# A change to a kernel

A Trainium2 kernel in raw Bass. Each change is traced through the code before it is run; then its result is given, and at the end why.

## The inputs

From the reference program:

~~~python
D_MODEL = 1024
BATCH = 1
SEQ = 128
DEPTH = 1
DEC_BATCH = 1
DEC_SEQ = 256
PAST_LEN = 128
GRID_W = 64
N_MIXERS = 2
N_SSM_LAYERS = (DEPTH + N_MIXERS - 1) // N_MIXERS
N_FNET_LAYERS = DEPTH // N_MIXERS
SSM_WIDTH = D_MODEL
SSM_GROUP = 16
SSM_GROUPS = SSM_WIDTH // SSM_GROUP
STATE_DIM = 64
FNET_GROUPS = 8
FNET_GROUP = D_MODEL // FNET_GROUPS
N_EXPERTS = 16
N_EXPERT_GROUPS = 4
EXPERTS_PER_GROUP = N_EXPERTS // N_EXPERT_GROUPS
TOP_K = 2
D_EXPERT = 1024
N_MOD = 6
EPS = 1e-6
DT_MIN = 1e-3
DT_MAX = 1e-1
kernel_name = "hybrid_s5_fnet_moe_diffusion_step"
_drawn_inputs = setup_inputs
def setup_inputs(seed: int = 0) -> dict:
    key = jax.random.key(seed)
    ks = iter(jax.random.split(key, 40))
    f32 = jnp.float32
    def nrm(shape, scale):
        return scale * jax.random.normal(next(ks), shape, f32)
    st_shape = (DEC_BATCH, N_SSM_LAYERS, 2, SSM_GROUPS, STATE_DIM)
    n_idx = jnp.arange(STATE_DIM, dtype=f32)
    lam_shape = (N_SSM_LAYERS, 2, SSM_GROUPS, STATE_DIM)
    return {
        "x_prompt": nrm((BATCH, SEQ, D_MODEL), 1.0),
        "x_sample": nrm((DEC_BATCH, DEC_SEQ, D_MODEL), 1.0),
        "c": nrm((DEC_BATCH, D_MODEL), 1.0),
        "state_ssm_re": nrm(st_shape, 0.3),
        "state_ssm_im": nrm(st_shape, 0.3),
        "c_ctx": nrm((D_MODEL,), 1.0),
        "norm_mix": 1.0 + nrm((DEPTH, D_MODEL), 0.02),
        "norm_ffn": 1.0 + nrm((DEPTH, D_MODEL), 0.02),
        "w_ada": nrm((DEPTH, D_MODEL, N_MOD * D_MODEL), 0.5 * D_MODEL ** -0.5),
        "b_ada": nrm((DEPTH, N_MOD * D_MODEL), 0.02),
        "ssm_w_in": nrm((N_SSM_LAYERS, D_MODEL, SSM_WIDTH), D_MODEL ** -0.5),
        "ssm_lam_re": -0.5 + nrm(lam_shape, 0.01),
        "ssm_lam_im": jnp.pi * n_idx + nrm(lam_shape, 0.01),
        "ssm_log_dt": jax.random.uniform(next(ks), (N_SSM_LAYERS, 2, SSM_GROUPS), f32,
                                         np.log(DT_MIN), np.log(DT_MAX)),
        "ssm_b_re": nrm((N_SSM_LAYERS, 2, SSM_GROUPS, STATE_DIM, SSM_GROUP), (2 * SSM_GROUP) ** -0.5),
        "ssm_b_im": nrm((N_SSM_LAYERS, 2, SSM_GROUPS, STATE_DIM, SSM_GROUP), (2 * SSM_GROUP) ** -0.5),
        "ssm_c_re": nrm((N_SSM_LAYERS, 2, SSM_GROUPS, SSM_GROUP, STATE_DIM), STATE_DIM ** -0.5),
        "ssm_c_im": nrm((N_SSM_LAYERS, 2, SSM_GROUPS, SSM_GROUP, STATE_DIM), STATE_DIM ** -0.5),
        "ssm_d": nrm((N_SSM_LAYERS, SSM_WIDTH), 1.0),
        "ssm_w_glu": nrm((N_SSM_LAYERS, SSM_WIDTH, 2 * D_MODEL), SSM_WIDTH ** -0.5),
        "fnet_w_out": nrm((N_FNET_LAYERS, D_MODEL, D_MODEL), D_MODEL ** -0.5),
        "router_w": nrm((D_MODEL, N_EXPERTS), D_MODEL ** -0.5),
        "router_b": nrm((N_EXPERTS,), 0.01),
        "moe_w_gate": nrm((DEPTH, N_EXPERTS, D_MODEL, D_EXPERT), D_MODEL ** -0.5),
        "moe_w_up": nrm((DEPTH, N_EXPERTS, D_MODEL, D_EXPERT), D_MODEL ** -0.5),
        "moe_w_down": nrm((DEPTH, N_EXPERTS, D_EXPERT, D_MODEL), D_EXPERT ** -0.5),
        "norm_final": 1.0 + nrm((D_MODEL,), 0.02),
    }
def setup_inputs(seed=0):
    import zlib
    import numpy as np
    out = dict(_drawn_inputs(seed))
    spreads = {}
    factors = {'norm_mix': 3.237, 'ssm_lam_re': 14.291, 'norm_final': 7.795, 'norm_ffn': 3.336}
    for name, (base, spread) in spreads.items():
        noise = np.random.default_rng([zlib.crc32(name.encode()), seed]).standard_normal(out[name].shape)
        drawn = base * np.exp(spread * noise) if base else spread * noise
        out[name] = __import__('jax').numpy.asarray(drawn.astype(out[name].dtype))
    for name, factor in factors.items():
        out[name] = (out[name] * factor).astype(out[name].dtype)
    return out
~~~

## The kernel

This version passes the check below. Parts that the changes do not touch are left out, as marked.

~~~python
from contextlib import ExitStack
import math
import concourse.bass as bass
from concourse import mybir
F32 = mybir.dt.float32
I32 = mybir.dt.int32
U32 = mybir.dt.uint32
ALU = mybir.AluOpType
ACT = mybir.ActivationFunctionType
AX = mybir.AxisListType
P = 128
D = 1024
KT = D // P
# ... lines 14 to 16 left out
G, GS, NS = 64, 16, 64
GP = G // 2
DG = 2 * GP
L = 4
CC, CL = T_CTX // L, T_LAT // L
C = CC + CL
CX = C + 1
SLOTS = CX + 1
NP_V = L + 1
NE, NGRP, EPG = 16, 4, 4
FE = 1024
CAP = 96
# ... lines 29 to 31 left out
ADA_BANK = (0, 6, 7)
ADA_SLOTS = (0, 1, 2, 3, 8, 9, 10)
OOB = 1 << 20
UNIT = 2048
NU = 12
# ... lines 37 to 45 left out
def build(nc, x_prompt, x_sample, c, state_re, state_im, c_ctx, norm_mix, norm_ffn, w_ada, b_ada,
          w_in, lam_re, lam_im, log_dt, b_re, b_im, c_re, c_im, ssm_d, w_glu, router_w, router_b,
# ... lines 48 to 53 left out
    with ctx:
        def sb(name, shape, dt=F32):
            return ctx.enter_context(nc.sbuf_tensor(name, shape, dt))
        def sem(name):
            return ctx.enter_context(nc.semaphore(name))
        ring = sb("ring", [P, NU, UNIT])
        sreg = sb("sreg", [P, 2 * SLOTS * DG])
        vreg = sb("vreg", [P, 2 * DG * NP_V * GS])
        tmat = sb("tmat", [P, GP, L * GS])
        ada = sb("ada", [P, 3, 512])
        gains = sb("gains", [P, 512])
        ident = sb("ident", [P, P])
# ... lines 66 to 73 left out
        i16 = sb("i16", [P, GS])
# ... lines 75 to 82 left out
        tab = tmat[:, :, :].rearrange("p g n -> p (g n)").rearrange("p (n g) -> p n g", g=DG)
        gate_rows = tmat[:, :, :].rearrange("p g n -> p (g n)").rearrange("p (a n) -> p a n", a=2)
        dskip = scan_t[:, :, :, :].rearrange("p a b n -> p (a b n)")[:, 0:256].rearrange(
            "p (a q h) -> p a q h", a=2, q=8)
        fins = scan_t[:, :, :, :].rearrange("p a b n -> p (a b n)")[0:2 * GP, 0:2 * P].rearrange(
            "p (d n) -> p d n", d=2)
# ... lines 89 to 102 stand in the diff
            a = region[:, off[0]:off[0] + n]
            off[0] += n
            return a
        bs3 = cut(sreg, 3 * DG * GS).rearrange("p (r g h) -> p r g h", r=3, g=DG)
        cs3 = cut(sreg, 3 * DG * GS).rearrange("p (r g h) -> p r g h", r=3, g=DG)
        t2 = cut(sreg, GP * NP_V * GS)
        hT = cut(sreg, KT * T).rearrange("p (k t) -> p k t", k=KT)
        off[0] = 0
        bnat = cut(vreg, UNIT)
        cnat = cut(vreg, UNIT)
# ... lines 113 to 118 left out
        off[0] = 2 * DG * NP_V * GS - NT * D
        x_sb = cut(vreg, NT * D).rearrange("p (t n) -> p t n", t=NT)
        V = vreg[:, :].rearrange("p (g r k h) -> p g r k h", r=2, k=NP_V, h=GS)
# ... lines 122 to 147 left out
        assert off[0] <= 2 * DG * NP_V * GS
        yo = ring[:, 8:10, :].rearrange("p a b -> p (a b)")[:, 0:NT * D].rearrange("p (t n) -> p t n", t=NT)
        y2c = ring[:, 4:7, :].rearrange("p a b -> p (a b)").rearrange("p (k t n) -> p k t n", k=2, t=NT)
        m_out = h2
        ps = [ctx.enter_context(nc.psum_tensor(f"ps{i}", [P, 512], F32)) for i in range(8)]
        ld_cond, ld_x, ld_lam, ld_bc, ld_rows, ld_dtab = (sem(n) for n in (
            "ld_cond", "ld_x", "ld_lam", "ld_bc", "ld_rows", "ld_dtab"))
        ld_ada = [sem(f"ld_ada{i}") for i in range(len(ADA_SLOTS))]
        ld_late = [sem(f"ld_late{i}") for i in range(4)]
# ... lines 157 to 164 stand in the diff
        pe_glu, pe_h2T, pe_logit, pe_pos = (sem(n) for n in (
            "pe_glu", "pe_h2T", "pe_logit", "pe_pos"))
        act_silu, act_sq, act_rt, act_trig, act_bc, act_pt, act_hT, act_u, act_uT, act_p, act_gelu = (
            sem(n) for n in ("act_silu", "act_sq", "act_rt", "act_trig", "act_bc", "act_pt", "act_hT",
                             "act_u", "act_uT", "act_p", "act_gelu"))
        act_yT, act_sig, act_h2T, act_score, act_fin, act_h0 = (sem(n) for n in (
            "act_yT", "act_sig", "act_h2T", "act_score", "act_fin", "act_h0"))
        dve_done, act_mo = sem("dve_done"), sem("act_mo")
        st_rows, ld_g1, ld_g2, ld_mod2 = (sem(n) for n in ("st_rows", "ld_g1", "ld_g2", "ld_mod2"))
        ld_y2 = [sem(f"ld_y2_{t}") for t in range(NT)]
        dve_dt, dve_trig, dve_bbar, dve_cs, dve_w, dve_v, dve_ms, dve_ada, dve_h, dve_k, dve_uT, dve_p = (
            sem(n) for n in ("dve_dt", "dve_trig", "dve_bbar", "dve_cs", "dve_w", "dve_v", "dve_ms",
                             "dve_ada", "dve_h", "dve_k", "dve_uT", "dve_p"))
        dve_h0, dve_scan, dve_x1, dve_h2, dve_mask, dve_slot, dve_cmax, dve_x2, dve_out = (sem(n) for n in (
            "dve_h0", "dve_scan", "dve_x1", "dve_h2", "dve_mask", "dve_slot", "dve_cmax", "dve_x2", "dve_out"))
        st_list, st_h2, st_out, st_scatter = (sem(n) for n in ("st_list", "st_h2", "st_out", "st_scatter"))
        unit_free, ld_idx, ld_xg, xt_ps, xt_ev, silu_done, prod_done, at_ps, at_ev, y_ev, y_sent = (
            sem(n) for n in ("unit_free", "ld_idx", "ld_xg", "xt_ps", "xt_ev", "silu_done", "prod_done",
                             "at_ps", "at_ev", "y_ev", "y_sent"))
        y_free, idx_ready, sidx_ready = sem("y_free"), sem("idx_ready"), sem("sidx_ready")
        ticks = [sem("gather_tick"), sem("send_tick"), y_free]
        flat_s = sreg[:, :]
        FS = 2 * SLOTS * DG
        def chunk_states(d0, slot0, dslot, swap):
            first = slot0 * DG + (GP if swap else 0)
            return bass.AP(flat_s.tensor, flat_s.offset + first,
                           [[FS, P], [(SLOTS + dslot) * DG, 2], [-GP if swap else GP, 2], [1, GP]])
# ... lines 192 to 195 left out
        def _(sp):
            def ada_piece(n):
                slot = n % len(ADA_SLOTS)
                if n >= len(ADA_SLOTS):
                    sp.wait_ge(pe_ada, n + 1 - len(ADA_SLOTS))
                sp.dma_start(ring[:, ADA_SLOTS[slot], :],
                             w_ada[0, n * P:(n + 1) * P, 0:UNIT]).then_inc(ld_ada[slot], 16)
# ... lines 203 to 206 left out
            for t in range(NT):
                src = x_prompt[0] if t == 0 else x_sample[0, (t - 1) * P:t * P, :]
                sp.dma_start(x_sb[:, t, :], src).then_inc(ld_x, 16)
            for n in range(KT):
# ... lines 211 to 219 stand in the diff
                    for q in range(4):
# ... lines 221 to 238 stand in the diff
                             ).then_inc(done, 16)
            sp.wait_ge(dve_ada, 3)
            for cond in range(2):
# ... lines 242 to 248 stand in the diff
            for t in range(NT):
                src = x_prompt[0] if t == 0 else x_sample[0, (t - 1) * P:t * P, :]
                sp.dma_start(x1[:, t, :], src).then_inc(ld_xagain, 16)
            for cond in range(2):
# ... lines 253 to 257 left out
            for r, dst in ((0, new_re), (1, new_im)):
                for d in range(2):
                    if r == 0:
                        sp.wait_ge(act_fin, d + 1)
                    sp.dma_start(dst[0, 0, d].rearrange("(g i) s -> g (i s)", i=2),
                                 fins[r * GP:(r + 1) * GP, d, :]).then_inc(st_out, 16)
            def load_unit(u, e):
                if u < KT:
                    for h, w in enumerate((w_gate, w_up)):
                        sp.dma_start(ring[:, u, h * D:(h + 1) * D],
                                     w[0, bass.ds(e, 1), u * P:(u + 1) * P, :].rearrange("a p n -> (a p) n")
                                     ).then_inc(ld_unit[u], 16)
                else:
                    for h in range(2):
                        k = 2 * (u - KT) + h
                        sp.dma_start(ring[:, u, h * D:(h + 1) * D],
# ... lines 274 to 310 left out
        def _(pool):
            n = [0]
            def after(ins):
                n[0] += 1
                ins.then_inc(pool_const, 1)
                pool.wait_ge(pool_const, n[0])
            pool.memset(ada[:], 0.0).then_inc(pool_zero, 1)
            pool.memset(gains[:], 0.0).then_inc(pool_zero, 1)
            pool.memset(dtab[:], 0.0).then_inc(pool_zero, 1)
            pool.memset(silu_c[:], 0.0).then_inc(pool_zero, 1)
            after(pool.memset(ident[:], 0.0))
            after(pool.affine_select(out=ident[:], in_=ident[:], compare_op=ALU.not_equal, fill=1.0, base=0,
                                     pattern=[[-1, P]], channel_multiplier=1))
            after(pool.memset(row_pick, 0.0))
# ... lines 325 to 337 stand in the diff
                n[0] += 1
                ins.then_inc(pool_late, 1)
                pool.wait_ge(pool_late, n[0])
            late(pool.memset(tri, 1.0))
# ... lines 342 to 349 left out
            for k in range(2):
                late(pool.iota(tokv[:, k, :, 0], pattern=[[P, NT]], base=0, channel_multiplier=1))
                late(pool.iota(tokv[:, k, :, 1], pattern=[[P, NT]], base=k * T, channel_multiplier=1))
            late(pool.memset(listi, OOB))
# ... lines 354 to 360 stand in the diff
            pool.wait_ge(dve_slot, 1)
            for k in range(2):
                for t in range(NT):
                    pool.indirect_dma_start(out=list_d, out_offset=bass.IndirectOffsetOnAxis(
# ... lines 365 to 374 left out
            def carry_waits(which, before):
                pool.wait_ge(ticks[which], before + 1)
                pool.tensor_tensor(pool_tick[:, which:which + 1], ident[0:1, 0:1], ident[0:1, 0:1], ALU.mult
# ... lines 378 to 422 left out
        def _(act):
# ... lines 424 to 426 left out
            for r, (b, cc) in enumerate(((b_re, c_re), (b_im, c_im))):
                act.dma_start(bnat[r * DG:(r + 1) * DG, :], b.rearrange("a d (g i) s h -> (a d g) (i s h)", i=2)
                              ).then_inc(ld_bc, 16)
                for i in range(2):
                    act.dma_start(cnat[r * DG:(r + 1) * DG, :].rearrange("p (h i s) -> p i h s", h=GS, i=2)[:, i],
                                  cc.rearrange("a d (g i) h s -> i (a d g) h s", i=2)[i]).then_inc(ld_bc, 16)
            act.wait_ge(pool_zero, 4)
# ... lines 434 to 449 left out
            act.activation(h0[:], ps[4][:, 0:P], ACT.Copy).then_inc(act_h0, 1)
            braw = t2[:, 0:2 * DG * GS].rearrange("p (r g h) -> p r g h", r=2, h=GS)
            for m in range(4):
                act.wait_ge(pe_bc, m + 1)
                act.activation(braw[:, :, :, 4 * m:4 * m + 4],
                               ps[5 + m % 2][:, :].rearrange("p (h r g) -> p r g h", h=4, r=2), ACT.Copy
# ... lines 456 to 459 left out
            for m in range(4):
                act.wait_ge(pe_bc, 5 + m)
                src = ps[5 + m % 2][:, :].rearrange("p (h r g) -> p r g h", h=4, r=2)
                act.activation(cs3[:, 0, :, 4 * m:4 * m + 4], src[:, 0], ACT.Copy)
                act.activation(cs3[:, 1, :, 4 * m:4 * m + 4], src[:, 1], ACT.Copy, scale=-1.0)
                act.activation(cs3[:, 2, :, 4 * m:4 * m + 4], src[:, 0], ACT.Copy, scale=-1.0).then_inc(act_bc, 1)
# ... lines 466 to 470 left out
            act.wait_ge(dve_ms, 1)
            act.activation(stat[:, 4:4 + NT], stat[:, 4:4 + NT], ACT.Sqrt).then_inc(act_rt, 1)
            for m in range(2 * NT):
                t, k0 = m // 2, 4 * (m % 2)
# ... lines 475 to 506 stand in the diff
                dst = yT[:, k, :].rearrange("p (c i) -> p c i", i=L)
# ... lines 508 to 514 stand in the diff
                    for m in range(KT):
                        store_yT(m)
            for d in range(2):
                act.wait_ge(pe_fin, d + 1)
                act.activation(fins[:, d, :], ps[4 + d][0:2 * GP, 0:P], ACT.Copy).then_inc(act_fin, 1)
            def store_h2T(t):
                for m in (2 * t, 2 * t + 1):
                    k0 = 4 * (m % 2)
                    act.wait_ge(pe_h2T, m + 1)
                    act.activation(h2T[:, k0:k0 + 4, t * P:(t + 1) * P],
                                   ps[4 + m % 2][:, :].rearrange("p (k n) -> p k n", k=4), ACT.Copy
# ... lines 526 to 550 left out
            def expert(it):
# ... lines 552 to 555 left out
                act.activation(aT[:, 0:2, :, :], ps[7][:, :].rearrange("p (t c n) -> p t c n", t=2, c=2), ACT.Copy
                               ).then_inc(at_ev, 1)
                act.wait_ge(at_ps, it * TT + 3)
                act.activation(aT[:, 2, :, :], ps[4][:, 256:512].rearrange("p (c n) -> p c n", c=2), ACT.Copy
# ... lines 560 to 562 left out
                for t in range(TT):
                    for j in range(2):
                        src = ps[3 + t // 2][32 * j:32 * j + 32, 256 * (t % 2):256 * (t % 2) + 256]
                        act.activation(yrow[32 * t:32 * t + 32, 256 * j:256 * j + 256], src, ACT.Copy
# ... lines 567 to 576 left out
            def first_expert(t):
                act.wait_ge(ld_y2[t], 32)
                act.activation(m_out[:, t, :], y2c[:, 0, t, :], ACT.Copy, scale=cmb[:, 0, t:t + 1]).then_inc(act_mo, 1)
# ... lines 580 to 589 left out
        def _(pe):
            def ada_piece(n):
                b, k = divmod(n, KT)
# ... lines 593 to 597 left out
                src = ring[:, ADA_SLOTS[slot] if b == 0 else 8 + n % 4, :]
                for j in range(4):
                    last = pe.matmul(ps[ADA_BANK[b]][32 * j:32 * j + 32, :], silu_c[:, k, :],
                                     src[:, j * 512:(j + 1) * 512], start=(k == 0), stop=(k == KT - 1))
                last.then_inc(pe_ada, 1)
            def spread(bank, b, j, cond):
                return pe.matmul(bank[:, :], row_pick[:, j, cond, :], ada[:, b, :], start=True, stop=True)
            pe.wait_ge(pool_const, 4)
            pe.wait_ge(ld_cond, 32)
            pe.transpose(ps[3][:, 0:16], rows[0:16, :], ident[0:16, 0:16]).then_inc(pe_tr, 1)
            pe.wait_ge(ld_lam, 16 * 5)
            pe.wait_ge(dve_dt, 1)
            pe.transpose(ps[4][:, 0:P], hnat, ident[:])
            pe.transpose(ps[7][:, 0:P], lnat, ident[:])
            pe.transpose(ps[7][:, P:P + DG], dtexp[0:DG, :], ident[0:DG, 0:DG]).then_inc(pe_tr, 1)
            pe.wait_ge(ld_bc, 16 * 6)
            for m in range(8):
# ... lines 615 to 617 left out
                for h in range(4 * (m % 4), 4 * (m % 4) + 4):
                    if m < 4:
                        src = nat.rearrange("p (n h) -> p n h", h=GS)[:, :, h]
                    else:
                        src = nat[:, h * P:(h + 1) * P]
                    last = pe.transpose(ps[5 + m % 2][:, (h % 4) * P:(h % 4 + 1) * P], src, ident[:])
                last.then_inc(pe_bc, 1)
# ... lines 625 to 629 left out
            for cond in range(2):
                for b in range(2):
                    spread(ps[4 * cond + b], 0, 2 + b, cond)
                    last = spread(ps[4 * cond + 2 + b], 0, b, cond)
                last.then_inc(pe_mod, 1)
            for m in range(2 * NT):
                t, k0 = m // 2, 4 * (m % 2)
                pe.wait_ge(dve_h, t + 1)
                if m >= 2:
                    pe.wait_ge(act_hT, m - 1)
                for k in range(k0, k0 + 4):
                    last = pe.transpose(ps[m % 2][:, (k % 4) * P:(k % 4 + 1) * P],
                                        x_sb[:, t, k * P:(k + 1) * P], ident[:])
# ... lines 643 to 648 stand in the diff
                    pe.wait_ge(act_u, m - 1)
                for k in range(KT):
# ... lines 651 to 668 stand in the diff
                    pe.wait_ge(act_uT if m % 2 == 0 else dve_uT, (m - 4) // 2 + (1 if m % 2 == 0 else 2))
                for g in range(4 * m, 4 * m + 4):
                    src = u_c[0:C, 2 * g:2 * g + 2, :, :].rearrange("p i j h -> p (i j h)")
                    last = pe.transpose(ps[4 + m % 4][:, (g % 4) * C:(g % 4 + 1) * C], src, ident[0:C, 0:C])
                last.then_inc(pe_uT, 1)
            pe.wait_ge(dve_v, 4)
            pe.wait_ge(act_pt, 32)
            for i in range(2):
                for mq in range(2):
                    bank = ps[2 * i + mq]
                    for m4 in range(4):
                        for q in range(4):
                            g = 4 * (4 * mq + m4) + q
                            out = bank[32 * q:32 * q + 32, 112 * m4:112 * m4 + 112]
                            for d in range(2):
                                for r in range(2):
                                    o = ((1 + r) * DG + d * GP + g) * GS
                                    lhs = flat_s[64 * i:64 * i + 64, o:o + 32]
                                    rhs = V[64 * i:64 * i + 64, d * GP + g, r, d:d + 4, :].rearrange("p k h -> p (k h)")
                                    last = pe.matmul(out[:, 48:112] if d == 0 else out[:, 0:64], lhs, rhs,
                                                     start=(m4 == 0 and d == 0 and r == 0), stop=True,
                                                     skip_group_check=True)
                    last.then_inc(pe_k, 1)
            pe.wait_ge(act_uT, 4)
            pe.wait_ge(dve_uT, 5)
# ... lines 694 to 757 stand in the diff
            pe.wait_ge(act_yT, 6)
            for d in range(2):
                slot = CC if d == 0 else 0
                pe.transpose(ps[4 + d][0:2 * GP, 0:P], S[:, d, slot, :, :].rearrange("p r g -> p (r g)"),
                             ident[:]).then_inc(pe_fin, 1)
            pe.wait_ge(act_yT, 8)
            pe.wait_ge(act_fin, 2)
            pe.wait_ge(ld_glu, 16 * KT)
            def transpose_h2(t):
                pe.wait_ge(dve_h2, t + 1)
                for m in (2 * t, 2 * t + 1):
# ... lines 769 to 771 left out
                    for k in range(k0, k0 + 4):
                        last = pe.transpose(ps[4 + m % 2][:, (k % 4) * P:(k % 4 + 1) * P],
                                            h2[:, t, k * P:(k + 1) * P], ident[:])
                    last.then_inc(pe_h2T, 1)
            def logits(t):
# ... lines 777 to 779 left out
                for k in range(KT):
                    last = pe.matmul(ps[6][:, t * NE:(t + 1) * NE], h2T[:, k, t * P:(t + 1) * P], rw[:, k, :],
                                     start=(k == 0), stop=(k == KT - 1))
                last.then_inc(pe_logit, 1)
            for m in range(6):
                t, half = m // 2, m % 2
                if m >= 2:
                    pe.wait_ge(dve_x1, m - 1)
                for part in range(2):
                    col = part * D + half * 512
                    for k in range(KT):
                        last = pe.matmul(ps[2 * (m % 2) + part][:, :], yT[:, k, t * P:(t + 1) * P],
                                         ring[:, 4 + k, col:col + 512], start=(k == 0), stop=(k == KT - 1))
                    last.then_inc(pe_glu, 1)
# ... lines 794 to 802 left out
            pe.wait_ge(pool_late, 13)
            for t in range(NT + 1):
                out = ps[7][:, t * NE:(t + 1) * NE]
                for u in range(min(t + 1, NT)):
                    last = pe.matmul(out, tri[:, 0 if u == t else 1, :], route[:, 20, u, :],
                                     start=(u == 0), stop=(u == min(t, NT - 1)))
            last.then_inc(pe_pos, 1)
            def transpose_x(nth):
                pe.wait_ge(ld_xg, nth * 16 + 16)
                for k in range(KT):
                    bank, col = (ps[5], k) if k < 5 else (ps[6], k - 5)
                    last = pe.transpose(bank[:, col * CAP:(col + 1) * CAP], xg[0:CAP, k * P:(k + 1) * P],
                                        ident[0:CAP, 0:CAP])
                last.then_inc(xt_ps, 1)
            def expert(it, last_of_round, tiles):
                pe.wait_ge(xt_ev, it * 2 + 2)
                pe.wait_ge(prod_done, it * TT + TT)
                for k in range(KT):
                    pe.wait_ge(ld_unit[k], it * 32 + 32)
                    w = ring[:, k, :].rearrange("p (a n) -> p a n", a=2)
                    for t in range(tiles):
                        for j in range(4):
                            last = pe.matmul(ps[t][32 * j:32 * j + 32, :], xgT[:, k, 32 * t:32 * t + 32],
                                             w[:, :, 256 * j:256 * j + 256], start=(k == 0), stop=(k == KT - 1))
                    last.then_inc(unit_free, 1)
                if not last_of_round:
                    transpose_x(it + 1)
                for t in range(tiles):
# ... lines 831 to 833 left out
                    for c2 in range(2):
                        out = ps[7][:, 256 * t + P * c2:256 * t + P * c2 + P] if t < 2 else \
                            ps[4][:, 256 + P * c2:256 + P * c2 + P]
                        last = pe.transpose(out, act_a[:, t, c2 * P:(c2 + 1) * P], ident[:])
                    last.then_inc(at_ps, 1 if t < tiles - 1 else 1 + TT - tiles)
                pe.wait_ge(at_ev, it * 2 + 2)
                pe.wait_ge(y_ev, it * 12 + 12)
                for kk in range(KT):
                    j, c2 = kk // 2, kk % 2
                    if c2 == 0:
                        pe.wait_ge(ld_unit[KT + j], it * 32 + 32)
                    for t in range(tiles):
                        for dj in range(4):
                            last = pe.matmul(ps[3 + t // 2][32 * dj:32 * dj + 32, 256 * (t % 2):256 * (t % 2) + 256],
                                             aT[:, t, c2, 32 * j:32 * j + 32],
                                             ring[:, KT + j, c2 * D + 256 * dj:c2 * D + 256 * dj + 256],
                                             start=(kk == 0 and t != 1), stop=(kk == KT - 1),
                                             skip_group_check=True)
                    if c2 == 1:
                        last.then_inc(unit_free, 1)
# ... lines 854 to 873 left out
        def _(dve):
# ... lines 875 to 880 left out
            tt, ts, stt, cp = dve.tensor_tensor, dve.tensor_scalar, dve.scalar_tensor_tensor, dve.tensor_copy
            dve.wait_ge(ld_lam, 16 * 5)
            cp(dtexp[0:DG, :].rearrange("p (i s) -> p i s", i=2),
               dtnat[0:DG, :].rearrange("p (i a) -> p i a", a=1).to_broadcast((DG, 2, NS))).then_inc(dve_dt, 1)
# ... lines 885 to 888 left out
            step(cp(LR, ps[7][:, 0:DG]), False)
            step(cp(LI, ps[7][:, DG:2 * DG]), False)
            step(cp(X, ps[7][:, P:P + DG]))
            def exp_of(out):
# ... lines 893 to 903 left out
                step(cp(intv, N_))
# ... lines 905 to 920 left out
            WR = tab[:, 14:18, :].rearrange("p n g -> p (n g)").rearrange("p (g k) -> p g k", k=L)
            WI = tab[:, 18:22, :].rearrange("p n g -> p (n g)").rearrange("p (g k) -> p g k", k=L)
# ... lines 923 to 927 left out
            step(cp(AI, tab[:, 6, :]))
# ... lines 929 to 931 left out
            for k in range(NP_V):
                for d in range(2):
                    g = slice(d * GP, (d + 1) * GP)
                    if k < L:
                        step(cp(WR[:, g, L - 1 - k if d == 0 else k], PR[:, g]), False)
                        step(cp(WI[:, g, L - 1 - k if d == 0 else k], PI_[:, g]), False)
                    step(cp(VR[:, g, k if d == 0 else L - k], PR[:, g]), False)
                    step(cp(VI[:, g, k if d == 0 else L - k], PI_[:, g]), False)
                if k < L:
# ... lines 941 to 946 left out
            step(cp(a4r[:], PR), False)
            step(cp(a4i[:, 1, :], PI_), False)
# ... lines 949 to 964 left out
            braw = t2[:, 0:2 * DG * GS].rearrange("p (r g h) -> p r g h", r=2, h=GS)
            def over_h(a):
                return a.rearrange("p (g a) -> p g a", a=1).to_broadcast((P, DG, GS))
# ... lines 968 to 976 left out
            def ada_rows(b):
                dve.wait_ge(pe_ada, KT * (b + 1))
# ... lines 979 to 987 left out
            def outer(out, tmp, pr, pi, three, r, g, nk):
                def powers(a):
                    return a[:, g, :].rearrange("p g (k a) -> p g k a", a=1).to_broadcast((P, GP, nk, GS))
                def rep(a):
                    return a[:, g, :].rearrange("p g (a h) -> p g a h", a=1).to_broadcast((P, GP, nk, GS))
# ... lines 993 to 995 left out
            tmp_w = t2[:, 0:GP * L * GS].rearrange("p (g k h) -> p g k h", k=L, h=GS)
            tmp_v = t2.rearrange("p (g k h) -> p g k h", k=NP_V, h=GS)
            def w_part(b):
                d, r = divmod(b, 2)
                if b >= 2:
                    dve.wait_ge(pe_w, 4 * (b - 1))
                outer(w_pow[:, b % 2], tmp_w, WR, WI, (bs3[:, 1 + r], bs3[:, r]), r,
                      slice(d * GP, (d + 1) * GP), L).then_inc(dve_w, 1)
                dve.wait_ge(dve_w, b + 1)
            def v_part(d, r):
                g = slice(d * GP, (d + 1) * GP)
                outer(V[:, g, r], tmp_v, VR, VI, (cs3[:, r], cs3[:, 1 + r]), r, g, NP_V).then_inc(dve_v, 1)
                dve.wait_ge(dve_v, 2 * d + r + 1)
            dve.wait_ge(act_rt, 1)
            step(dve.reciprocal(stat[:, 4:4 + NT], stat[:, 4:4 + NT]))
            def modulate(t, src, dst, rows4, done):
                for b in range(2):
                    c2 = slice(512 * b, 512 * b + 512)
                    step(stt(dst[:, t, c2], src[:, t, c2], stat[:, 4 + t:5 + t], rows4[b], ALU.mult, ALU.mult),
# ... lines 1015 to 1018 left out
            for t in range(NT):
                dve.wait_ge(pe_mod, 1 if t == 0 else 2)
# ... lines 1021 to 1033 left out
            for q in range(4):
                a = slice(32 * q, 32 * q + 32)
                step(cp(i16[a, :], ident[a, 32 * q:32 * q + 16]), q == 3)
            dve.wait_ge(ld_dtab, 16 * 8)
            step(tt(dskip, i16[:, :].rearrange("p (a b h) -> p a b h", a=1, b=1).to_broadcast((P, 2, 8, GS)),
                    dtab[:, :, :].rearrange("p a (q h) -> p a q h", h=1).to_broadcast((P, 2, 8, GS)), ALU.mult))
            dve.wait_ge(pe_w, 16)
            step(dve.memset(uT[:, :, CC:CC + 1], 0.0), False)
            n_ut = n[0]
            for m in range(1, 8, 2):
                dve.wait_ge(pe_uT, m + 1)
                src = ps[4 + m % 4][:, 0:4 * C].rearrange("p (g c) -> p g c", c=C)
                step(cp(uT[:, 4 * m:4 * m + 4, 0:CC], src[:, :, 0:CC]), False)
                cp(uT[:, 4 * m:4 * m + 4, CC + 1:CX], src[:, :, CC:C]).then_inc(dve_uT, 2 if m == 1 else 1)
            for m in range(4):
                i, mq = m // 2, m % 2
# ... lines 1050 to 1063 stand in the diff
            step(cp(S[:, 0, CC + 1, :, :], hv[:, :, 0, :]), False)
            step(cp(S[:, 1, CX, :, :], hv[:, :, 1, :]))
            A4R = a4r[:, :].rearrange("p (d a g) -> p d a g", d=2, a=1).to_broadcast((P, 2, 2, GP))
            A4I = a4i[:, :, :].rearrange("p r (d g) -> p d r g", d=2)
            prev = [0, 0]
            for k in range(CL - 1):
                live = [st for st in range(2) if k < (CC, CL - 1)[st]]
                f = [k, CC + 1 + k]
                b = [CC - k, CX - k]
# ... lines 1073 to 1093 left out
            for t in range(NT):
                for half in range(2):
                    m = 2 * t + half
                    c2 = slice(512 * half, 512 * half + 512)
                    dve.wait_ge(act_sig, m + 1)
                    step(tt(prod, sig, ps[2 * (m % 2)][:, :], ALU.mult))
                    step(tt(prod, prod, gate_rows[:, 1 if t else 0, c2], ALU.mult))
                    tt(x1[:, t, c2], x1[:, t, c2], prod, ALU.add).then_inc(dve_x1, 1)
# ... lines 1102 to 1110 left out
            dve.wait_ge(pool_late, 13)
# ... lines 1112 to 1139 left out
            step(cp(mk.rearrange("p t (g m) -> p t g m", g=NGRP),
# ... lines 1141 to 1158 left out
            step(cp(counts[:], ps[7][:, NT * NE:(NT + 1) * NE]))
            step(dve.tensor_reduce(cmax[:], ps[7][:, NT * NE:(NT + 1) * NE], AX.X, ALU.max))
            cp(cmaxi[:], cmax[:]).then_inc(dve_cmax, 1)
# ... lines 1162 to 1167 left out
            for k in range(2):
                step(tt(route[:, 22 + k], route[:, 21], oh[k], ALU.mult))
                step(dve.tensor_reduce(route[:, 19, k, 0:NT], route[:, 22 + k], AX.X, ALU.add))
                ins = cp(sloti[:, k, :], route[:, 19, k, 0:NT])
# ... lines 1172 to 1174 left out
            def evict_x(nth):
                dve.wait_ge(xt_ps, nth + 1)
                cp(xgT[:, 0:5, :], ps[5][:, 0:5 * CAP].rearrange("p (k n) -> p k n", k=5)).then_inc(xt_ev, 1)
                cp(xgT[:, 5:8, :], ps[6][:, 0:3 * CAP].rearrange("p (k n) -> p k n", k=3)).then_inc(xt_ev, 1)
            def expert(it, last_of_round):
# ... lines 1180 to 1186 left out
                for t in range(TT):
                    for j in range(2, 4):
                        src = ps[3 + t // 2][32 * j:32 * j + 32, 256 * (t % 2):256 * (t % 2) + 256]
                        cp(yrow[32 * t:32 * t + 32, 256 * j:256 * j + 256], src).then_inc(y_ev, 1)
# ... lines 1191 to 1230 left out
_OUTS = [("y_prompt", (1, T_CTX, D)), ("y_sample", (1, T_LAT, D)),
         ("new_re", (1, 1, 2, G, NS)), ("new_im", (1, 1, 2, G, NS))]
# ... lines 1233 to 1247 left out
~~~

## The check

Each version is built for the chip and then run in the instruction-level simulator with its race detector on. The run must end, and the outputs must be finite and agree with the reference within bounds. A version can fail by a data race, a semaphore race, a deadlock, NaN or inf, wrong values, a read of memory that it has not written, or a refusal by the build. The simulator fills memory that was never written with NaN and refuses most reads of bytes that still belong to an earlier tile. The race detector takes semaphore waits and drains, with what follows from them, as order. Queue order serves between TensorE's matmuls and transposes, except in the row-tile case below; on another engine it does not order a compute instruction's write after an earlier compute instruction's read, whatever the distance. It also counts as data races, when nothing orders them, two engines on one PSUM bank and 32-partition quadrant, reads included; two matmuls from different row tiles of one tiling mode into one bank and quadrant; and two Pool instructions in which different Q7 cores both read or both write the same 16 partitions, the cores being counted from each operand's start partition. A wait on an engine's compute instruction covers its earlier compute instructions. Most reads of SBUF or PSUM bytes last written under another tensor's name are refused, padding included.

## Change 1, to the kernel above

~~~diff
--- before.py
+++ after.py
@@ -89,14 +89,16 @@
         row_pick = ring[:, 11, 0:8 * P].rearrange("p (j c n) -> p j c n", j=4, c=2)
         u_c = ring[:, 0:2, :].rearrange("p a b -> p (a b)").rearrange("p (g i h) -> p g i h", i=L, h=GS)
         y_b = ring[:, 0:2, :].rearrange("p a b -> p (a b)")[:, 0:KT * 4 * CX].rearrange(
-            "p (n b c) -> p n b c", n=KT, b=4)
-        pick = ring[:, 1, UNIT - L * 80:UNIT].rearrange("p (t n) -> p t n", t=L)
+            "p (k b c) -> p k b c", k=KT, b=4)
+        pick = ring[:, 1, UNIT - L * 32:UNIT].rearrange("p (t n) -> p t n", t=L)
         w_pow = ring[:, 2:4, :].rearrange("p a (g k h) -> p a g k h", k=L, h=GS)
         uT = ring[:, 2:4, :].rearrange("p a b -> p (a b)")[:, 0:GP * CX].rearrange("p (g c) -> p g c", c=CX)
         yT = ring[:, 2:4, :].rearrange("p a b -> p (a b)")[:, 0:KT * T].rearrange("p (k t) -> p k t", k=KT)
-        kpad = ring[:, 7, 0:16 * 112].rearrange("p (a q w) -> p a q w", a=2, q=8)
+        kpad = ring[:, 0, 0:16 * 112].rearrange("p (a q w) -> p a q w", a=2, q=8)
         win = ring[:, 4:8, :].rearrange("p a b -> p (a b)").rearrange("p (k n) -> p k n", k=KT)
-        pt = ring[:, 8:12, :].rearrange("p a b -> p (a b)").rearrange("p (g r s) -> p g r s", r=2, s=NS)
+        pads = ring[:, 4:12, :].rearrange("p a b -> p (a b)").rearrange("p (n j) -> p n j", j=P)
+        pt = [pads[:, (1 - d) * 2 * GP:(2 - d) * 2 * GP, :].rearrange("p (g r) j -> p g r j", r=2) for d in range(2)]
+        v_pad = pads.rearrange("p (g d r) j -> p g d r j", d=2, r=2)
         S = sreg[:, :].rearrange("p (d c r g) -> p d c r g", d=2, c=SLOTS, r=2)
         off = [0]
         def cut(region, n):
@@ -157,8 +159,8 @@
         ld_win, ld_tmat, ld_glu, ld_xagain, ld_route = (sem(n) for n in (
             "ld_win", "ld_tmat", "ld_glu", "ld_xagain", "ld_route"))
         ld_unit = [sem(f"ld_unit{u}") for u in range(NU)]
-        pool_zero, pool_const, pool_late, pool_pick = (sem(n) for n in (
-            "pool_zero", "pool_const", "pool_late", "pool_pick"))
+        pool_zero, pool_const, pool_late, pool_pick, pool_pad, act_vpad = (sem(n) for n in (
+            "pool_zero", "pool_const", "pool_late", "pool_pick", "pool_pad", "act_vpad"))
         pe_tr, pe_ada, pe_bc, pe_w, pe_mod, pe_hT, pe_u, pe_uT, pe_k, pe_p, pe_y, pe_fin, pe_yT = (
             sem(n) for n in ("pe_tr", "pe_ada", "pe_bc", "pe_w", "pe_mod", "pe_hT", "pe_u", "pe_uT",
                              "pe_k", "pe_p", "pe_y", "pe_fin", "pe_yT"))
@@ -211,9 +213,6 @@
                 ada_piece(n)
             for k in range(KT):
                 sp.dma_start(win[:, k, :], w_in[0, k * P:(k + 1) * P, :]).then_inc(ld_win, 16)
-            sp.wait_ge(pe_u, 8)
-            for k in range(3):
-                sp.dma_start(ring[:, 4 + k, :], w_glu[0, k * P:(k + 1) * P, :]).then_inc(ld_glu, 16)
             sp.wait_ge(dve_k, 1)
             for i in range(2):
                 for j in range(L):
@@ -221,18 +220,13 @@
                         dst = tmat[64 * i + 16 * j:64 * i + 16 * j + 16, q:GP:4, :]
                         sp.dma_start(dst, kpad[32 * q:32 * q + 16, i, :, (3 - j) * GS:(7 - j) * GS]
                                      ).then_inc(ld_tmat, 16)
-            sp.wait_ge(pe_p, 32)
+            sp.wait_ge(pe_p, 16)
             for n in range(KT, 3 * KT):
                 b, k = divmod(n, KT)
                 if n >= KT + 4:
                     sp.wait_ge(pe_ada, n - 3)
                 sp.dma_start(ring[:, 8 + n % 4, :],
                              w_ada[0, k * P:(k + 1) * P, b * UNIT:(b + 1) * UNIT]).then_inc(ld_late[n % 4], 16)
-            sp.wait_ge(ld_tmat, 16 * 32)
-            for k in range(3, KT):
-                if k >= 4:
-                    sp.wait_ge(pe_ada, 3 * KT - KT + k + 1)
-                sp.dma_start(ring[:, 4 + k, :], w_glu[0, k * P:(k + 1) * P, :]).then_inc(ld_glu, 16)
             def load_rows(dst, cond, b, j, done):
                 sp.dma_start(dst, rows_d[cond:cond + 1, b - 1, j:j + 2, :].rearrange("a j n -> a (j n)"
                                                                                     ).broadcast_to((P, D))
@@ -242,7 +236,9 @@
                 sp.dma_start(rows_d[cond].rearrange("b j n -> j b n"), ada[cond:P:32, 1:3, :]
                              ).then_inc(st_rows, 16)
             sp.wait_ge(st_rows, 32)
-            sp.wait_ge(pe_y, 4)
+            for k in range(KT):
+                sp.wait_ge(pe_y, k + 1)
+                sp.dma_start(ring[:, 4 + k, :], w_glu[0, k * P:(k + 1) * P, :]).then_inc(ld_glu, 16)
             for cond in range(2):
                 load_rows(gate_rows[:, cond, :], cond, 1, 0, ld_g1)
             sp.wait_ge(pe_fin, 2)
@@ -325,13 +321,24 @@
             after(pool.affine_select(out=row_pick, in_=row_pick, compare_op=ALU.not_equal, fill=1.0, base=0,
                                      pattern=[[-32, 4], [-1, 2], [0, P]], channel_multiplier=1))
             assert n[0] == 4
+            def zero_blocks(n0, n1, before):
+                for i in range(2):
+                    pool.memset(pads[64 * i:64 * i + 64, n0:n1, 64 * (1 - i):64 * (2 - i)], 0.0).then_inc(pool_pad, 1)
+                    pool.wait_ge(pool_pad, before + i + 1)
+            pool.wait_ge(pe_ada, KT)
+            pool.wait_ge(pe_mod, 2)
+            zero_blocks(2 * GP, 4 * GP, 0)
+            pool.wait_ge(pe_u, 8)
+            zero_blocks(0, 2 * GP, 2)
             pool.wait_ge(pe_uT, 8)
-            after(pool.memset(pick, 0.0))
-            for c2 in range(2):
-                pool.tensor_copy(pick[:, :, 16 + 32 * c2:32 + 32 * c2],
-                                 ident[:, 64 * c2:64 * c2 + 64].rearrange("p (t h) -> p t h", h=GS)
+            for i in range(2):
+                pool.tensor_copy(pick[:, :, 16 * i:16 * i + 16],
+                                 ident[:, 64 * i:64 * i + 64].rearrange("p (t h) -> p t h", h=GS)
                                  ).then_inc(pool_pick, 1)
-            pool.wait_ge(pe_y, 4)
+                pool.wait_ge(pool_pick, i + 1)
+            pool.wait_ge(pe_ada, 3 * KT)
+            zero_blocks(2 * GP, 4 * GP, 4)
+            pool.wait_ge(pe_y, 8)
             pool.wait_ge(pe_fin, 2)
             n[0] = 0
             def late(ins):
@@ -354,7 +361,7 @@
             assert n[0] == 13
             pool.dma_start(list_d.rearrange("(p a) v -> p (a v)", p=P), listi).then_inc(st_list, 16)
             pool.wait_ge(dve_scan, 1)
-            pool.wait_ge(pe_y, 4)
+            pool.wait_ge(pe_y, 8)
             pool.memset(xg, 0.0).then_inc(pool_late, 1)
             pool.wait_ge(pool_late, 14)
             pool.wait_ge(st_list, 16)
@@ -475,32 +482,51 @@
                 act.wait_ge(pe_hT, m + 1)
                 act.activation(hT[:, k0:k0 + 4, t * P:(t + 1) * P],
                                ps[m % 2][:, :].rearrange("p (k n) -> p k n", k=4), ACT.Copy).then_inc(act_hT, 1)
+            def store_W(batch):
+                d, r = divmod(batch, 2)
+                act.wait_ge(pool_pad, 2)
+                for w in range(4 * batch, 4 * batch + 4):
+                    act.wait_ge(pe_w, w + 1)
+                    g0 = (w % 4) * 8
+                    for i in range(2):
+                        a = slice(64 * i, 64 * i + 64)
+                        act.activation(pt[d][a, g0:g0 + 8, r, a],
+                                       ps[2 * (w % 2) + i][a, :].rearrange("p (g s) -> p g s", s=NS), ACT.Copy
+                                       ).then_inc(act_pt, 1)
             for m in range(8):
                 i, half = m // 2, m % 2
                 act.wait_ge(pe_u, m + 1)
                 act.activation(u_c[0:C, 32 * half:32 * half + 32, i, :],
                                ps[4 + m % 2][0:C, :].rearrange("p (g h) -> p g h", h=GS), ACT.Copy
                                ).then_inc(act_u, 1)
-                for w in range(4 * m, min(4 * m + 4, 16)):
-                    act.wait_ge(pe_w, w + 1)
-                    r = (w // 4) % 2
-                    g0 = (w // 8) * GP + (w % 4) * 8
-                    for i in range(2):
-                        bank = ps[2 * (w % 2) + i]
-                        act.activation(pt[64 * i:64 * i + 64, g0:g0 + 8, r, :],
-                                       bank[64 * i:64 * i + 64, :].rearrange("p (g s) -> p g s", s=NS), ACT.Copy
-                                       ).then_inc(act_pt, 1)
+                if m < 2:
+                    store_W(m)
+            store_W(2)
+            store_W(3)
             for m in range(0, 8, 2):
                 act.wait_ge(pe_uT, m + 1)
                 src = ps[4 + m % 4][:, 0:4 * C].rearrange("p (g c) -> p g c", c=C)
                 act.activation(uT[:, 4 * m:4 * m + 4, 0:CC], src[:, :, 0:CC], ACT.Copy)
                 act.activation(uT[:, 4 * m:4 * m + 4, CC + 1:CX], src[:, :, CC:C], ACT.Copy).then_inc(act_uT, 1)
-            for m in range(32):
+            for m in range(0, 32, 2):
                 d, g0 = m // 16, 2 * (m % 16)
                 act.wait_ge(pe_p, m + 1)
-                act.activation(S[0:64, d, 1 - d:1 - d + CX, :, g0:g0 + 2].rearrange("p c r g -> p g r c"),
-                               ps[2 * (m % 4)][0:64, 0:4 * CX].rearrange("p (g r c) -> p g r c", g=2, r=2),
+                act.activation(S[:, d, 1 - d:1 - d + CX, :, g0:g0 + 2].rearrange("p c r g -> p g r c"),
+                               ps[m % 8][:, 0:4 * CX].rearrange("p (g r c) -> p g r c", g=2, r=2),
                                ACT.Copy).then_inc(act_p, 1)
+            for half in range(2):
+                if half == 0:
+                    act.wait_ge(pe_p, 32)
+                    act.wait_ge(dve_v, 4)
+                else:
+                    act.wait_ge(pe_ada, 3 * KT)
+                for i in range(2):
+                    a = slice(64 * i, 64 * i + 64)
+                    for d in range(2):
+                        g = slice(16 * half, 16 * half + 16)
+                        act.activation(v_pad[a, g, d, :, a],
+                                       V[a, d * GP + 16 * half:d * GP + 16 * half + 16, :, 1 - d:5 - d, :].rearrange(
+                                           "p g r k h -> p g r (k h)"), ACT.Copy).then_inc(act_vpad, 1)
             def store_yT(k):
                 act.wait_ge(pe_yT, k + 1)
                 src = ps[k][:, 0:L * CX].rearrange("p (i c) -> p c i", i=L)
@@ -508,7 +534,7 @@
                 act.activation(dst[:, 0:CC, :], src[:, 0:CC, :], ACT.Copy)
                 act.activation(dst[:, CC:C, :], src[:, CC + 1:CX, :], ACT.Copy).then_inc(act_yT, 1)
             for k in range(KT):
-                act.wait_ge(pe_y, k // 2 + 1)
+                act.wait_ge(pe_y, k + 1)
                 act.activation(y_b[:, k, :, :], ps[k][:, 0:4 * CX].rearrange("p (b c) -> p b c", b=4),
                                ACT.Gelu_apprx_tanh).then_inc(act_gelu, 1)
                 if k == KT - 1:
@@ -643,6 +669,18 @@
                 last.then_inc(pe_hT, 1)
             pe.wait_ge(act_hT, 6)
             pe.wait_ge(ld_win, 16 * KT)
+            def transpose_W(batch):
+                pe.wait_ge(dve_w, batch + 1)
+                for w in range(4 * batch, 4 * batch + 4):
+                    if w >= 2:
+                        pe.wait_ge(act_pt, 2 * (w - 1))
+                    for g in range(8 * (w % 4), 8 * (w % 4) + 8):
+                        for i in range(2):
+                            a = slice(64 * i, 64 * i + 64)
+                            last = pe.matmul(ps[2 * (w % 2) + i][a, (g % 8) * NS:(g % 8 + 1) * NS],
+                                             w_pow[:, batch % 2, g, :, :].rearrange("p k h -> p (k h)"),
+                                             ident[:, a], start=True, stop=True)
+                    last.then_inc(pe_w, 1)
             for m in range(8):
                 i, half = m // 2, m % 2
                 if m >= 2:
@@ -651,18 +689,10 @@
                     last = pe.matmul(ps[4 + m % 2][0:C, :], hT[:, k, i:T:L], win[:, k, half * 512:(half + 1) * 512],
                                      start=(k == 0), stop=(k == KT - 1))
                 last.then_inc(pe_u, 1)
-                for w in range(4 * m, min(4 * m + 4, 16)):
-                    if w % 4 == 0:
-                        pe.wait_ge(dve_w, m + 1)
-                    if w >= 2:
-                        pe.wait_ge(act_pt, 2 * (w - 1))
-                    for g in range(8 * (w % 4), 8 * (w % 4) + 8):
-                        for i in range(2):
-                            a = slice(64 * i, 64 * i + 64)
-                            last = pe.matmul(ps[2 * (w % 2) + i][a, (g % 8) * NS:(g % 8 + 1) * NS],
-                                             w_pow[a, m % 2, g, :, :].rearrange("p k h -> p (k h)"),
-                                             ident[a, a], start=True, stop=True)
-                    last.then_inc(pe_w, 1)
+                if m < 2:
+                    transpose_W(m)
+            transpose_W(2)
+            transpose_W(3)
             pe.wait_ge(act_u, 8)
             for m in range(8):
                 if m >= 4:
@@ -694,64 +724,53 @@
             pe.wait_ge(dve_k, 1)
             for m in range(32):
                 d, g0 = m // 16, 2 * (m % 16)
-                if m >= 4:
-                    pe.wait_ge(act_p, m - 3)
-                    pe.wait_ge(dve_p, m - 3)
+                if m == 16:
+                    pe.wait_ge(pool_pad, 4)
+                if m >= 8:
+                    pe.wait_ge(dve_p if m % 2 else act_p, (m - 8) // 2 + 1)
                 for gi in range(2):
                     for r in range(2):
-                        for i in range(2):
-                            a = slice(64 * i, 64 * i + 64)
-                            o = (2 * gi + r) * CX
-                            last = pe.matmul(ps[2 * (m % 4) + i][a, o:o + CX], pt[a, d * GP + g0 + gi, r, :],
-                                             uT[a, g0 + gi, :], start=True, stop=True)
+                        o = (2 * gi + r) * CX
+                        last = pe.matmul(ps[m % 8][:, o:o + CX], pt[d][:, g0 + gi, r, :], uT[:, g0 + gi, :],
+                                         start=True, stop=True)
                 last.then_inc(pe_p, 1)
-            def y_parts(kk):
-                for b in range(4):
-                    for c2 in range(2):
-                        yield (8 * kk + 2 * b + c2, [ps[2 * kk + i][64 * c2:64 * c2 + 64, b * CX:(b + 1) * CX]
-                                                     for i in range(2)], b == 0)
-            def y_inside(kk):
-                for g, out, first in y_parts(kk):
+            def y_inside(k):
+                for q in range(4):
                     for i in range(2):
                         a = slice(64 * i, 64 * i + 64)
-                        pe.matmul(out[i], tmat[a, g, :], uT[a, g, :], start=first, stop=False,
-                                  skip_group_check=True)
-            def y_state(kk):
-                parts = list(y_parts(kk))
-                for b in range(4):
+                        pe.matmul(ps[k][a, q * CX:(q + 1) * CX], tmat[a, 4 * k + q, :], uT[a, 4 * k + q, :],
+                                  start=(q == 0), stop=False, skip_group_check=True)
+            def y_state(k):
+                for q in range(4):
                     for d in range(2):
                         for r in range(2):
-                            for g, out, _ in parts[2 * b:2 * b + 2]:
-                                for i in range(2):
-                                    a = slice(64 * i, 64 * i + 64)
-                                    last = pe.matmul(
-                                        out[i], V[a, d * GP + g, r, 1 - d:5 - d, :].rearrange("p k h -> p (k h)"),
-                                        S[a, d, d:d + CX, r, g], start=False, stop=(d == 1 and r == 1),
-                                        skip_group_check=True)
+                            last = pe.matmul(ps[k][:, q * CX:(q + 1) * CX], v_pad[:, 4 * k + q, d, r, :],
+                                             S[:, d, d:d + CX, r, 4 * k + q], start=False,
+                                             stop=(d == 1 and r == 1), skip_group_check=True)
                 last.then_inc(pe_y, 1)
             def y_channels(k):
-                pe.wait_ge(act_gelu, 2 * (k // 2) + 2)
+                pe.wait_ge(act_gelu, k + 1)
                 for t in range(L):
-                    for i in range(2):
-                        for q in range(2):
-                            last = pe.matmul(ps[k][64 * q:64 * q + 64, t * CX:(t + 1) * CX],
-                                             pick[:, t, 16 - 16 * i:80 - 16 * i],
-                                             y_b[:, 2 * (k // 2) + i, 2 * (k % 2) + q, :],
-                                             start=(i == 0), stop=(i == 1))
+                    for q in range(4):
+                        last = pe.matmul(ps[k][32 * q:32 * q + 32, t * CX:(t + 1) * CX], pick[:, t, :],
+                                         y_b[:, k, q, :], start=True, stop=True)
                 last.then_inc(pe_yT, 1)
-            pe.wait_ge(act_p, 32)
-            pe.wait_ge(dve_p, 32)
+            pe.wait_ge(act_p, 16)
+            pe.wait_ge(dve_p, 16)
             pe.wait_ge(ld_tmat, 16 * 32)
-            for kk in range(3):
-                y_inside(kk)
+            for k in range(6):
+                y_inside(k)
             for n in range(KT, 3 * KT):
                 ada_piece(n)
             pe.wait_ge(dve_scan, 1)
-            for kk in range(3):
-                y_state(kk)
+            pe.wait_ge(act_vpad, 8)
+            pe.wait_ge(pool_pad, 6)
+            for k in range(6):
+                y_state(k)
             pe.wait_ge(dve_ada, 3)
-            y_inside(3)
-            y_state(3)
+            for k in (6, 7):
+                y_inside(k)
+                y_state(k)
             pe.wait_ge(pool_pick, 2)
             for k in range(KT):
                 y_channels(k)
@@ -1050,14 +1069,13 @@
                 dve.wait_ge(pe_k, m + 1)
                 step(cp(kpad[:, i, 4 * mq:4 * mq + 4, :], ps[m][:, 0:448].rearrange("p (q w) -> p q w", w=112)))
             tt(kpad[:, :, :, 48:64], kpad[:, :, :, 48:64], dskip, ALU.add).then_inc(dve_k, 1)
-            for m in range(32):
+            for m in range(1, 32, 2):
                 d, g0 = m // 16, 2 * (m % 16)
                 dve.wait_ge(pe_p, m + 1)
-                cp(S[64:P, d, 1 - d:1 - d + CX, :, g0:g0 + 2].rearrange("p c r g -> p g r c"),
-                   ps[2 * (m % 4) + 1][64:P, 0:4 * CX].rearrange("p (g r c) -> p g r c", g=2, r=2)
-                   ).then_inc(dve_p, 1)
-            dve.wait_ge(act_p, 32)
-            dve.wait_ge(dve_p, 32)
+                cp(S[:, d, 1 - d:1 - d + CX, :, g0:g0 + 2].rearrange("p c r g -> p g r c"),
+                   ps[m % 8][:, 0:4 * CX].rearrange("p (g r c) -> p g r c", g=2, r=2)).then_inc(dve_p, 1)
+            dve.wait_ge(act_p, 16)
+            dve.wait_ge(dve_p, 16)
             dve.wait_ge(act_h0, 1)
             hv = h0[:, :].rearrange("p (r d g) -> p r d g", r=2, d=2)
             step(dve.memset(S[:, 0, 0, :, :], 0.0), False)
~~~

### Trace

1. Hunks in order.
   - Views: the first axis of `y_b` is renamed `k`, `pick` shrinks to 4×32 floats, `kpad` moves from ring 7 to ring 0, `pads` covers ring 4..11, with `pt` and `v_pad` as views of it.
   - Semaphores: `pool_pad` and `act_vpad` are added.
   - SP: the early `w_glu` loads and the `ld_tmat` wait go, the late ada gate becomes `pe_p` 16, and `w_glu` piece k loads after `pe_y` k+1.
   - Pool: `zero_blocks` runs three times, `pick` is filled by two copies, and `pe_y` waits become 8.
   - ACT: `store_W` is split out, `S` copies take even m on all partitions, `v_pad` is filled, and gelu waits per k.
   - PE: `transpose_W` uses K=128; the state, `y_state` and `y_channels` matmuls are reshaped.
   - DVE: `S` copies take odd m.

2. Sizes. CC=32 and CL=64 give C=96, CX=97. `y_b` takes 8·4·97=3104 floats: all of ring 0 and ring 1 up to 1056. `pick` sits at 1920..2047 of ring 1, and `kpad` takes 1792 floats of ring 0. `pads` holds 8·2048/128=128 blocks. `pt[0]` is blocks 64..127 (ring 8..11), `pt[1]` blocks 0..63 (ring 4..7). `v_pad` block is n=4g+2d+r, so g=4k..4k+3 is blocks 16k..16k+15, exactly ring 4+k.

3. Does `kpad` overwrite live `u_c`? The DVE loop `for m in range(1, 8, 2)` ends with `pe_uT` ≥ 8, after every transpose reading `u_c`. The transposes followed `pe.wait_ge(act_u, 8)`, which covers ACT's writes. Does `y_b` overwrite `kpad` while the tmat DMAs read it? ACT waits `pe_y`, and PE waited `ld_tmat, 16 * 32`: 2·4·4=32 DMAs. Both close despite the removed SP wait.

4. Is the first zeroing early? Pool waits `pe_ada` 8, so all first pieces in slots 0..3 and 8..10 are consumed, and `pe_mod` 2, so the row spreads from `row_pick` (ring 11) are done. Ring 4..7 is zeroed after `pe_u` 8, when `win` is dead. Each half memset starts at partition 0 or 64; Q7 cores are counted from the start, but every memset is followed by its `pool_pad` wait (1,2,...,6), and earlier Pool writes were waited through `pool_const`. One engine increments this semaphore. No race remains here.

5. W phase. For w=0 and 1, banks 0..3 are free after `act_hT` 6 and the modulation reads counted by `dve_h`. For w=2 the wait is `act_pt` 2, the two copies of w=0; for w=15 it is 28, the copies through w=13. The output is `w_pow[:,...]`ᵀ times `ident[:, a]`: K=128, M=64, placed at rows `a`; the other half multiplies identity zeros, so the value equals the old block. ACT order is u0, W0, u1, W1, u2..u7, W2, W3, and PE uses the same order. `store_W(2)` writes ring 4..7 only after ACT saw `pe_u` 8. `store_W(0)` needs `pool_pad` 2, whose inputs precede it on PE. DVE's third batch asks `pe_w` 4, met by W0. The total of `act_pt` is 32. No cycle.

6. State phase. `pt[d]` is block diagonal: 8 pairs per w over four w cover all 32 pairs, and zeros fill the rest. PE reads `pt[1]` first at m=16, after `pool_pad` 4; `pt[0]` is covered by ACT's `pool_pad` 2 and PE's `act_pt` 32. The banks are m%8. m=8 waits `act_p` 1, the copy of m=0; m=9 waits `dve_p` 1, the copy of m=1; m=31 waits `dve_p` 12, the copy of m=23. Parity fixes one reader per bank, so ACT and DVE never share a bank. Before m=0, banks 0..3 are covered by `dve_k` and 4..7 by `act_uT` 4 and `dve_uT` 5. The `S` writes are disjoint in g between ACT and DVE; both final counts are 16.

7. Late ada. SP waits `pe_p` 16, meaning m=0..15 (all d=0) are done, so `pt[0]` in ring 8..11 is dead. The later slots wait `pe_ada` n-3. PE accumulates in banks 6 and 7, while `y_inside(0..5)` uses 0..5. `y_inside(6)` comes after `dve_ada` 3, so the ada readers are done.

8. `v_pad`. Half 0 goes to ring 4..7 after `pe_p` 32, when `pt[1]` is dead; its off-diagonal zeros from `pool_pad` 4 are not overwritten, since the early `w_glu` loads are gone. Half 1 goes to ring 8..11 after `pe_ada` 24; Pool rezeroes there at the same time, but in the opposite column blocks. 2·2·2=8 increments meet `act_vpad` 8, and PE also waits `pool_pad` 6. ACT blocking on `pe_ada` 24 does not starve PE: the visible PE path from `y_inside` to the ada pieces uses no further ACT result. V itself is complete by `dve_v` 4.

9. Can `y_state` lose the partial sum? `y_inside` starts at q=0 in each 64-partition half; q=1..3 find clear bits and overwrite. Row tile 0 writes quadrants 0 and 1, row tile 64 writes 2 and 3, so the two never meet in a quadrant. `y_state` then adds over all 128 partitions with start=False; the Trainium skill says such a matmul adds where the bit is set. Its row tile is the full array, a different tiling mode from `y_inside`. For k=6 and 7 the 128-row matmul follows directly. The collision rule counts different row tiles of one mode, and the skill states that matmuls start and complete in program order. This closes as a conflict within one mode, though it is the new adjacency with the least margin.

10. `y_channels`. `pick[p,t,16i+h]` is one at p=64i+16t+h; two copies of 16 columns write all 32, so dropping the memset leaves no unwritten bytes. Output row 32q+16i+h of bank k is channel 128k+32q+16i+h, as `yT` needs. Four column tiles start separately and do not accumulate. Bank k is rewritten after `act_gelu` k+1.

11. `w_glu` into ring 4+k waits `pe_y` k+1, the last reader of exactly that unit's `v_pad` blocks. Gate rows enter `tmat` after that loop reaches `pe_y` 8. Pool's `pe_y` waits of 8 match eight increments. PE waits `ld_glu` only after `pe_fin`; SP's loads do not depend on that.

12. Hidden lines could contain another `pe_y` or `dve_p` count, but every printed one matches. The riskiest new access is the `w_glu` DMA over `v_pad`, closed by `sp.wait_ge(pe_y, k + 1)` with unit alignment 16k. No failure was found; the forecast is a pass, with some doubt left on the mixed 64-row and 128-row accumulation.

Verdict before the run: it passes the check (chance of passing: 81 in 100).

### Result

The version passed the check.

## Why change 1 passed

A near version failed with a data race:

~~~text
RaceCondition: Serialization hazard (Pool instruction with Q7 core 0 writing SBUF partitions 64-79 then Pool instruction with Q7 core 4 writing SBUF partitions 64-79): the earlier instruction is Pool instruction #17 and engine Pool is only synchronized with Pool instructions through #15 when the current instruction issues; two Q7 cores both reading, or both writing, the same 16 SBUF partitions at the same time can corrupt data and hang the Pool engine (seen on trn2 hardware). Make the Pool engine wait for the earlier instruction's completion before it issues the current one.
Earlier instruction:
[cut]
~~~

From that version to this one:

~~~diff
--- before.py
+++ after.py
@@ -322,12 +322,13 @@
                                      pattern=[[-32, 4], [-1, 2], [0, P]], channel_multiplier=1))
             assert n[0] == 4
-            def zero_blocks(n0, n1):
+            def zero_blocks(n0, n1, before):
                 for i in range(2):
                     pool.memset(pads[64 * i:64 * i + 64, n0:n1, 64 * (1 - i):64 * (2 - i)], 0.0).then_inc(pool_pad, 1)
+                    pool.wait_ge(pool_pad, before + i + 1)
             pool.wait_ge(pe_ada, KT)
             pool.wait_ge(pe_mod, 2)
-            zero_blocks(2 * GP, 4 * GP)
+            zero_blocks(2 * GP, 4 * GP, 0)
             pool.wait_ge(pe_u, 8)
-            zero_blocks(0, 2 * GP)
+            zero_blocks(0, 2 * GP, 2)
             pool.wait_ge(pe_uT, 8)
             for i in range(2):
@@ -335,6 +336,7 @@
                                  ident[:, 64 * i:64 * i + 64].rearrange("p (t h) -> p t h", h=GS)
                                  ).then_inc(pool_pick, 1)
+                pool.wait_ge(pool_pick, i + 1)
             pool.wait_ge(pe_ada, 3 * KT)
-            zero_blocks(2 * GP, 4 * GP)
+            zero_blocks(2 * GP, 4 * GP, 4)
             pool.wait_ge(pe_y, 8)
             pool.wait_ge(pe_fin, 2)
~~~

The place most exposed is `zero_blocks`, new in this change. Its two memsets cover `pads[64 * i:64 * i + 64, ...]`, one starting at partition 0 and one at 64. Q7 cores are counted from the operand's start partition, so in the second memset core 0 writes partitions 64-79. A Pool instruction starting at partition 0 that spans them writes 64-79 with core 4. The message names that pair of cores on those partitions, in two Pool instructions with no wait between them that covers the earlier one; the rule comes from the message and the check. The GPSIMD page of the Trainium skill agrees that consecutive Pool instructions are no barrier between cores.

`pool.wait_ge(pool_pad, before + i + 1)` holds Pool until each memset completes. With `before` 0, 2 and 4 the waited values are 1 to 6, matching six increments.

The near version lacked these waits and the `pool_pick` one. Its `pe_uT` wait before the `pick` copies covers only the first call's memsets, through ACT's `pool_pad` 2 in `store_W` and PE's `act_pt` waits; nothing before those copies waits for the second call's memsets. Instruction #17 is likely the `i == 1` memset of a `zero_blocks` call, and the later one likely a 128-partition `pick` copy; the message as printed does not identify them. The wait on `pool_pick` orders the two copies and the memset after them. That each wait alone is needed was not run.

On a chip. No chip run of this version is shown, and a pass in the simulator leaves that open.

The trace in hindsight. The forecast was right. Step 4 decided it: cores counted from the start partition, and "every memset is followed by its `pool_pad` wait (1,2,...,6)". It did not follow the `pick` copies, whose `pool_pick` waits are also part of the repair.



The pass settles, for the simulator, step 9's doubt about 64-row and 128-row matmuls in one bank, and step 12's about hidden counts. Step 5, for the modulation reads that `dve_h` counts, and step 7, for the ada readers behind `dve_ada`, lean partly on left-out lines.

To carry over. When a change adds Pool compute instructions whose operands start at different partitions, count the Q7 cores from each start and check that Pool waits for the earlier instruction's completion before the next that touches the same partitions.
